# A change to a kernel

A Trainium2 kernel in Tile. Each change is traced through the code before it is run; then its result is given, and at the end why.

## The reference

~~~python
import jax, jax.numpy as jnp
from jax import lax
import numpy as np
D_MODEL = 1024
BATCH = 1
SEQ = 512
DEPTH = 1
CHUNK = 64
D_RNN = 1280
RNN_HEADS = 20
RNN_HEAD_DIM = D_RNN // RNN_HEADS
CONV_WIDTH = 4
LRU_C = 8.0
D_SGU = 1024
SGU_GROUPS = 8
SGU_GROUP_DIM = D_SGU // SGU_GROUPS
SGU_BLOCK = 128
N_BRANCH = 2
D_FF = 4 * D_MODEL
D_IN = 2 * D_RNN + 2 * D_SGU + N_BRANCH * D_MODEL
EPS = 1e-6
kernel_name = "hybrid_rglru_sgu_gated_encoder"
def rmsnorm(x, g):
    xf = x.astype(jnp.float32)
    y = xf * lax.rsqrt(jnp.mean(xf * xf, axis=-1, keepdims=True) + EPS)
    return (y * g.astype(jnp.float32)).astype(x.dtype)
def layernorm(x, g, b):
    xf = x.astype(jnp.float32)
    mu = jnp.mean(xf, axis=-1, keepdims=True)
    xc = xf - mu
    y = xc * lax.rsqrt(jnp.mean(xc * xc, axis=-1, keepdims=True) + EPS)
    return (y * g.astype(jnp.float32) + b.astype(jnp.float32)).astype(x.dtype)
def causal_depthwise_conv(x, w, b):
    s = x.shape[1]
    xp = jnp.pad(x, ((0, 0), (CONV_WIDTH - 1, 0), (0, 0)))
    y = b
    for k in range(CONV_WIDTH):
        y = y + xp[:, k:k + s, :] * w[k]
    return y
def rg_lru(x, w_a, b_a, w_x, b_x, lam):
    bsz, s, _ = x.shape
    xh = x.reshape(bsz, s, RNN_HEADS, RNN_HEAD_DIM)
    r = jax.nn.sigmoid(jnp.einsum('bshi,hij->bshj', xh, w_a) + b_a).reshape(bsz, s, D_RNN)
    i = jax.nn.sigmoid(jnp.einsum('bshi,hij->bshj', xh, w_x) + b_x).reshape(bsz, s, D_RNN)
    log_a = (-LRU_C * r.astype(jnp.float32)) * jax.nn.softplus(-lam.astype(jnp.float32))
    a = jnp.exp(log_a)
    norm = jnp.sqrt(-jnp.expm1(2.0 * log_a))
    u = norm * (i * x).astype(jnp.float32)
    def combine(left, right):
        a_l, b_l = left
        a_r, b_r = right
        return a_l * a_r, a_r * b_l + b_r
    _, h = lax.associative_scan(combine, (a, u), axis=1)
    return h.astype(x.dtype)
def spatial_gating(u, v, w_s, b_s, ln_g, ln_b):
    bsz, s, _ = u.shape
    nblk = s // SGU_BLOCK
    v = layernorm(v, ln_g, ln_b)
    vb = v.reshape(bsz, nblk, SGU_BLOCK, SGU_GROUPS, SGU_GROUP_DIM)
    chunk_id = jnp.arange(SGU_BLOCK) // CHUNK
    mask = (chunk_id[:, None] >= chunk_id[None, :]).astype(w_s.dtype)
    mixed = jnp.einsum('gts,bnsgc->bntgc', w_s * mask, vb)
    mixed = mixed + jnp.transpose(b_s)[None, None, :, :, None]
    return u * mixed.reshape(bsz, s, D_SGU)
def hybrid_layer(x, norm_mix_g, w_in, conv_w, conv_b, lru_w_a, lru_b_a, lru_w_x, lru_b_x,
                 lru_lambda, sgu_ln_g, sgu_ln_b, sgu_w_s, sgu_b_s, w_branch_a, w_branch_b,
                 w_out, norm_ffn_g, w_up, w_down):
    h = rmsnorm(x, norm_mix_g)
    proj = jnp.einsum('bsd,de->bse', h, w_in)
    cuts = np.cumsum([D_RNN, D_RNN, D_SGU, D_SGU, D_MODEL])
    x_rnn, g_rnn, u, v, gate_a, gate_b = jnp.split(proj, cuts, axis=-1)
    xr = causal_depthwise_conv(x_rnn, conv_w, conv_b)
    ya = rg_lru(xr, lru_w_a, lru_b_a, lru_w_x, lru_b_x, lru_lambda) * jax.nn.gelu(g_rnn)
    ya = jnp.einsum('bsr,rd->bsd', ya, w_branch_a)
    yb = spatial_gating(jax.nn.gelu(u), jax.nn.gelu(v), sgu_w_s, sgu_b_s, sgu_ln_g, sgu_ln_b)
    yb = jnp.einsum('bsc,cd->bsd', yb, w_branch_b)
    merged = jax.nn.sigmoid(gate_a) * ya + jax.nn.sigmoid(gate_b) * yb
    x = x + jnp.einsum('bsd,de->bse', merged, w_out)
    h2 = rmsnorm(x, norm_ffn_g)
    f = jnp.square(jax.nn.relu(jnp.einsum('bsd,df->bsf', h2, w_up)))
    return x + jnp.einsum('bsf,fd->bsd', f, w_down)
def setup_inputs(seed: int = 0) -> dict:
    key = jax.random.key(seed)
    ks = jax.random.split(key, 24)
    f32 = jnp.float32
    def nrm(k, shape, scale):
        return jax.random.normal(k, shape, f32) * scale
    a_c = jax.random.uniform(ks[7], (DEPTH, D_RNN), f32, 0.9, 0.999)
    a0 = a_c ** (1.0 / LRU_C)
    lru_lambda = jnp.log(a0) - jnp.log1p(-a0)
    return {
        "x": nrm(ks[0], (BATCH, SEQ, D_MODEL), 1.0),
        "norm_mix_g": 1.0 + nrm(ks[1], (DEPTH, D_MODEL), 0.02),
        "w_in": nrm(ks[2], (DEPTH, D_MODEL, D_IN), D_MODEL ** -0.5),
        "conv_w": nrm(ks[3], (DEPTH, CONV_WIDTH, D_RNN), CONV_WIDTH ** -0.5),
        "conv_b": nrm(ks[4], (DEPTH, D_RNN), 0.02),
        "lru_w_a": nrm(ks[5], (DEPTH, RNN_HEADS, RNN_HEAD_DIM, RNN_HEAD_DIM), RNN_HEAD_DIM ** -0.5),
        "lru_b_a": nrm(ks[6], (DEPTH, RNN_HEADS, RNN_HEAD_DIM), 0.02),
        "lru_w_x": nrm(ks[8], (DEPTH, RNN_HEADS, RNN_HEAD_DIM, RNN_HEAD_DIM), RNN_HEAD_DIM ** -0.5),
        "lru_b_x": nrm(ks[9], (DEPTH, RNN_HEADS, RNN_HEAD_DIM), 0.02),
        "lru_lambda": lru_lambda,
        "sgu_ln_g": 1.0 + nrm(ks[10], (DEPTH, D_SGU), 0.02),
        "sgu_ln_b": nrm(ks[11], (DEPTH, D_SGU), 0.02),
        "sgu_w_s": nrm(ks[12], (DEPTH, SGU_GROUPS, SGU_BLOCK, SGU_BLOCK), SGU_BLOCK ** -0.5),
        "sgu_b_s": 1.0 + nrm(ks[13], (DEPTH, SGU_GROUPS, SGU_BLOCK), 0.02),
        "w_branch_a": nrm(ks[14], (DEPTH, D_RNN, D_MODEL), D_RNN ** -0.5),
        "w_branch_b": nrm(ks[15], (DEPTH, D_SGU, D_MODEL), D_SGU ** -0.5),
        "w_out": nrm(ks[16], (DEPTH, D_MODEL, D_MODEL), D_MODEL ** -0.5),
        "norm_ffn_g": 1.0 + nrm(ks[17], (DEPTH, D_MODEL), 0.02),
        "w_up": nrm(ks[18], (DEPTH, D_MODEL, D_FF), D_MODEL ** -0.5),
        "w_down": nrm(ks[19], (DEPTH, D_FF, D_MODEL), D_FF ** -0.5),
        "final_norm_g": 1.0 + nrm(ks[20], (D_MODEL,), 0.02),
    }
def reference(x, norm_mix_g, w_in, conv_w, conv_b, lru_w_a, lru_b_a, lru_w_x, lru_b_x,
              lru_lambda, sgu_ln_g, sgu_ln_b, sgu_w_s, sgu_b_s, w_branch_a, w_branch_b,
              w_out, norm_ffn_g, w_up, w_down, final_norm_g):
    for l in range(DEPTH):
        x = hybrid_layer(x, norm_mix_g[l], w_in[l], conv_w[l], conv_b[l], lru_w_a[l], lru_b_a[l],
                         lru_w_x[l], lru_b_x[l], lru_lambda[l], sgu_ln_g[l], sgu_ln_b[l],
                         sgu_w_s[l], sgu_b_s[l], w_branch_a[l], w_branch_b[l], w_out[l],
                         norm_ffn_g[l], w_up[l], w_down[l])
    return rmsnorm(x, final_norm_g)
_first_inputs = setup_inputs
def setup_inputs(seed=0):
    import zlib
    import numpy as np
    out = dict(_first_inputs(seed))
    spreads = {}
    factors = {'norm_mix_g': 3.885,
     'lru_b_a': 60.502,
     'lru_b_x': 51.103,
     'sgu_ln_g': 36.175,
     'sgu_ln_b': 33.39,
     'sgu_b_s': 29.128,
     'norm_ffn_g': 14.147,
     'final_norm_g': 8.813,
     'conv_b': 7.129}
    for name, (base, spread) in spreads.items():
        noise = np.random.default_rng([zlib.crc32(name.encode()), seed]).standard_normal(out[name].shape)
        drawn = base * np.exp(spread * noise) if base else spread * noise
        out[name] = __import__('jax').numpy.asarray(drawn.astype(out[name].dtype))
    for name, factor in factors.items():
        out[name] = (out[name] * factor).astype(out[name].dtype)
    return out
_narrow_inputs = setup_inputs
def setup_inputs(seed=0):
    out = dict(_narrow_inputs(seed))
    wider = {'conv_b': 3.97,
     'lru_b_a': 4.02,
     'lru_b_x': 4.13,
     'sgu_ln_g': 4.03,
     'sgu_ln_b': 4.03,
     'sgu_b_s': 4.01,
     'final_norm_g': 3.35}
    for name, times in wider.items():
        mean = out[name].mean()
        out[name] = (mean + times * (out[name] - mean)).astype(out[name].dtype)
    return out
_drawn_inputs = setup_inputs
def setup_inputs(seed=0):
    import zlib
    import numpy as np
    out = dict(_drawn_inputs(seed))
    spreads = {}
    factors = {}
    for name, (base, spread) in spreads.items():
        noise = np.random.default_rng([zlib.crc32(name.encode()), seed]).standard_normal(out[name].shape)
        drawn = base * np.exp(spread * noise) if base else spread * noise
        out[name] = __import__('jax').numpy.asarray(drawn.astype(out[name].dtype))
    for name, factor in factors.items():
        out[name] = (out[name] * factor).astype(out[name].dtype)
    return out
~~~

## The kernel

This version passes the check below.

~~~python
from contextlib import ExitStack
import numpy as np
import concourse.bass as bass
import concourse.tile as tile
from concourse import mybir
from concourse.masks import make_identity
from concourse._compat import with_exitstack
F32 = mybir.dt.float32
F32R = mybir.dt.float32r
AF = mybir.ActivationFunctionType
ALU = mybir.AluOpType
P = 128
T = 512
D = 1024
KT = D // P
R = 1280
RT = R // P
NB = T // P
G = 8
FF = 4096
NCH = 4
FT = FF // NCH // P
EPS = 1e-6
UB = 8
WARM = 10
ORDER = (
    "gb0 x0 gb1 g0 gb2 x1 gb3 g1 gb4 x2 bb0 g2 bb1 x3 gb5 g3 bb2 x4 gb6 g4 bb3 x5 gb7 g5 bb4 x6 ga0 g6 "
    "bb5 x7 ga1 g7 bb6 x8 ga2 g8 bb7 x9 ga3 g9 ga4 ga5 ga6 ga7 ba0 ba1 ba2 ba3 ba4 ba5 ba6 ba7"
)
ORDER = [(s[:-1], int(s[-1])) for s in ORDER.split()]
C_GMIX = 0
C_GFFN = C_GMIX + KT
C_CW = C_GFFN + KT
C_CB = C_CW + 4 * RT
C_BA = C_CB + RT
C_BX = C_BA + RT
C_LAM = C_BX + RT
C_BS = C_LAM + RT
NPAR = C_BS + G
PRODUCTS = ("p1", "p2", "p5", "p6", "p3", "p7", "p4")
HK = KT // 2
HT = T // 2
AHEAD = 120
def mlp_steps():
    steps = [("up", 0, j) for j in range(FT)]
    for c in range(NCH):
        more = [("up", c + 1, j) for j in range(FT)] if c + 1 < NCH else []
        for q in PRODUCTS:
            steps.append(("dn", c, q))
            steps += more[:1]
            more = more[1:]
        steps += more
    return steps
@with_exitstack
def trunk(ctx: ExitStack, tc: tile.TileContext, xT, wall, wdn, lruw, wsT, par, ln, out):
    nc = tc.nc
    n_units = wall.shape[0]
    const = ctx.enter_context(tc.tile_pool(name="const", bufs=1))
    wp = ctx.enter_context(tc.tile_pool(name="wp", bufs=3))
    ps_stack = ExitStack()
    ps = ps_stack.enter_context(tc.tile_pool(name="ps", bufs=8, space=bass.MemoryType.PSUM, reuse_waits="tile"))
    x_stack, t_stack = ExitStack(), ExitStack()
    xp = x_stack.enter_context(tc.tile_pool(name="xp", bufs=24, side="right", reuse_waits="tile"))
    tp = t_stack.enter_context(tc.tile_pool(name="tp", bufs=52, reuse_waits="tile"))
    def t2(name, dt=F32, shape=None):
        return tp.tile(shape or [P, T], dt, tag="t2", name=name)
    def tx(name, dt=F32):
        return xp.tile([P, T], dt, tag="tx", name=name)
    def psum(name):
        return ps.tile([P, T], F32, tag="ps", name=name)
    par_sb = const.tile([P, NPAR], F32, name="par_sb")
    def pc(i):
        return par_sb[:, i : i + 1]
    ones = const.tile([P, P], F32, name="ones")
    nc.vector.memset(ones, 1.0 / D)
    warm = psum("warm")
    for _ in range(WARM):
        nc.tensor.matmul(warm[:, 0:P], ones, ones, start=True, stop=True)
    eps_t = const.tile([P, 1], F32, name="eps_t")
    nc.vector.memset(eps_t, EPS)
    first_table = const.tile([P, 1], F32, name="first_table")
    nc.scalar.activation(first_table, eps_t, AF.Sqrt)
    def split(src, hi, lo, scale=None):
        if scale is None:
            nc.scalar.activation(hi, src, AF.Copy)
            nc.vector.tensor_tensor(out=lo, in0=src, in1=hi.bitcast(F32), op=ALU.subtract)
        else:
            nc.scalar.activation(hi, src, AF.Copy, scale=scale)
            nc.vector.scalar_tensor_tensor(
                out=lo, in0=src, scalar=scale, in1=hi.bitcast(F32), op0=ALU.mult, op1=ALU.subtract
            )
    def parts(name, src, scale=None, shape=None, new=None):
        if new is None:
            hi, lo = t2(f"{name}h", F32R, shape), t2(f"{name}l", F32R, shape)
        else:
            hi, lo = new(f"{name}h", F32R), new(f"{name}l", F32R)
        split(src, hi, lo, scale)
        return hi, lo
    now = [0]
    due = {}
    mp = [None]
    def later(n, fn):
        due.setdefault(now[0] + n, []).append(fn)
    def tick():
        now[0] += 1
        for fn in due.pop(now[0], []):
            fn()
    n_first = n_units - NCH * FT
    items = [("u", u) for u in range(n_first)]
    steps = mlp_steps()
    for s in steps:
        if s[0] == "up":
            items.append(("u", n_first + s[1] * FT + s[2]))
        else:
            items += [("d", s[1], s[2], h) for h in range(2)]
    raws, ready, summed = {}, {}, set()
    dn_raw = {}
    pos = [0]
    def load_item(n, pieces=1):
        if n >= len(items) or items[n][0] != "u" or n in raws:
            return
        u = items[n][1]
        raws[n] = wp.tile([P, UB * P], F32, tag="wraw", name=f"wraw{u}")
        w = UB * P // pieces
        for i in range(pieces):
            nc.sync.dma_start(out=raws[n][:, i * w : (i + 1) * w], in_=wall[u][:, i * w : (i + 1) * w])
    def load_down(c, j):
        if c >= NCH:
            return
        q, h = ("b11", "b21", "b12", "b22")[j // 2], j % 2
        t = dn_raw[c, q, h] = mp[0].tile([P, 2 * T], F32, tag="raw", name=f"raw{c}{q}{h}", bufs=8)
        nc.sync.dma_start(out=t, in_=wdn[c, j])
    def sum_item(n):
        if n >= len(items) or items[n][0] != "d" or n in summed:
            return
        summed.add(n)
        _, c, q, h = items[n]
        terms = {
            "p5": ("b12", "b12", "b11"), "p6": ("b12", "b22", "b12"), "p7": ("b11", "b12", "b11"), "p4": ("b21", "b21", "b12")
        }.get(q)
        if terms:
            out_, in0, in1 = (dn_raw[c, x, h] for x in terms)
            nc.vector.tensor_tensor(out=out_, in0=in0, in1=in1, op=ALU.subtract)
    def by_dma(n):
        kind = items[n][0]
        return n >= n_first and (kind == "u" or (items[n][1] == NCH - 1 and items[n][2] in ("p2", "p6", "p3", "p4")))
    def split_item(n, pieces=1):
        if n >= len(items) or n in ready:
            return
        hi = wp.tile([P, UB * P], F32R, tag="whi", name=f"whi{n}", bufs=4)
        lo = wp.tile([P, UB * P], F32R, tag="wlo", name=f"wlo{n}", bufs=4)
        if items[n][0] == "u":
            src = raws.pop(n)
        else:
            _, c, q, h = items[n]
            sum_item(n)
            src = dn_raw[c, {"p1": "b11", "p2": "b21", "p5": "b12", "p6": "b12", "p3": "b22", "p7": "b11", "p4": "b21"}[q], h]
        if by_dma(n):
            nc.scalar.activation(hi, src, AF.Copy)
            nc.scalar.activation(lo, hi.bitcast(F32), AF.Copy, scale=-1.0)
            nc.gpsimd.dma_start(out=lo, in_=src, accum_op=ALU.add)
        else:
            w = UB * P // pieces
            for i in range(pieces):
                sl = slice(i * w, (i + 1) * w)
                split(src[:, sl], hi[:, sl], lo[:, sl])
        ready[n] = (hi, lo)
    def item():
        n = pos[0]
        pos[0] += 1
        ready.pop(n - 1, None)
        ahead = 3 if n < n_first - 1 else 4
        for i in range(ahead):
            split_item(n + i)
        for i in range(ahead, ahead + 2):
            sum_item(n + i)
        for i in range(ahead, 6):
            load_item(n + i)
        return ready[n]
    block = [UB, None]
    def blocks(n=1):
        if block[0] == UB:
            block[:] = [0, item()]
        sl = slice(block[0] * P, (block[0] + n) * P)
        block[0] += n
        return block[1][0][:, sl], block[1][1][:, sl]
    def mm3(acc, lhs, rhs, start, stop):
        nc.tensor.matmul(acc, lhs[0], rhs[0], start=start, stop=False)
        nc.tensor.matmul(acc, lhs[0], rhs[1], start=False, stop=False)
        nc.tensor.matmul(acc, lhs[1], rhs[0], start=False, stop=stop)
    def col_tile(name, mov):
        acc = psum(name)
        n = len(mov)
        for k in range(n):
            mm3(acc, blocks(), mov[k], k == 0, k == n - 1)
        return acc
    xts = [t2(f"xt{k}") for k in range(KT)]
    def load_x(k):
        nc.sync.dma_start(out=xts[k], in_=xT[k])
    nc.sync.dma_start(out=par_sb, in_=par)
    load_x(0)
    load_item(0, 2)
    load_x(1)
    load_x(2)
    load_item(1)
    load_x(3)
    load_x(4)
    load_item(2)
    for k in range(5, KT):
        load_x(k)
    xg = [None] * KT
    ssq = t2("ssq")
    def x_in(k):
        xg[k] = parts(f"xg{k}", xts[k], pc(C_GMIX + k), new=tx)
    def x_sq(k):
        if k == 0:
            nc.gpsimd.tensor_tensor(out=ssq, in0=xts[k], in1=xts[k], op=ALU.mult)
        else:
            sq = t2(f"sq{k}")
            nc.scalar.activation(sq, xts[k], AF.Square)
            nc.gpsimd.tensor_tensor(out=ssq, in0=ssq, in1=sq, op=ALU.add)
    with tc.manual_schedule():
        x_in(0)
        split_item(0, 2)
    r_tok = const.tile([P, NB], F32, name="r_tok")
    r_b = const.tile([P, T], F32, name="r_b")
    def rms_in():
        ms_t = psum("ms_t")
        for b in range(NB):
            nc.tensor.matmul(
                ms_t[:, 2 * b : 2 * b + 2], ssq[:, b * P : (b + 1) * P], ones[:, 0:2], start=True, stop=True
            )
        ms_b = psum("ms_b")
        nc.tensor.matmul(ms_b, ones, ssq, start=True, stop=True)
        nc.scalar.activation(
            r_tok, ms_t[:, 0 : 2 * NB].rearrange("p (b c) -> p b c", c=2)[:, :, 0], AF.Sqrt, bias=eps_t
        )
        nc.scalar.activation(r_b, ms_b, AF.Sqrt, bias=eps_t)
        nc.vector.reciprocal(r_tok, r_tok)
        nc.vector.reciprocal(r_b, r_b)
    def tok_half(name, h, mid=None):
        acc = [psum(f"{name}{h}_{b}") for b in range(NB)]
        for k in range(KT):
            if mid is not None:
                mid(k)
            w = blocks(4)
            for i, (wi, xi) in enumerate(((0, 0), (1, 0), (0, 1))):
                for b in range(NB):
                    nc.tensor.matmul(
                        acc[b], xg[k][xi][:, b * P : (b + 1) * P], w[wi],
                        start=k == 0 and i == 0, stop=k == KT - 1 and i == 2,
                    )
            if k % 2:
                tick()
        return acc
    def first(k):
        if k + 1 < KT:
            x_in(k + 1)
        if k < 6:
            x_sq(k)
        if k == 4:
            x_sq(6)
            x_sq(7)
        if k == KT - 1:
            rms_in()
    v_t = [[t2(f"v{b}_{h}") for h in range(2)] for b in range(NB)]
    u_t = [[tx(f"u{b}_{h}") for h in range(2)] for b in range(NB)]
    stats = const.tile([P, NB, 2, 6], F32, name="stats")
    mv = const.tile([P, NB, 2], F32, name="mv")
    rstd = const.tile([P, NB], F32, name="rstd")
    def v_out(h, acc):
        for b in range(NB):
            nc.scalar.activation(v_t[b][h], acc[b], AF.Gelu_apprx_tanh, scale=r_tok[:, b : b + 1])
            nc.vector.bn_stats(out=stats[:, b, h, :], in_=v_t[b][h])
    def v_stats():
        for b in range(NB):
            nc.vector.bn_aggr(out=mv[:, b, :], in_=stats[:, b, :, :].rearrange("p a c -> p (a c)"))
        nc.scalar.activation(rstd, mv[:, :, 1], AF.Sqrt, bias=eps_t)
        nc.vector.reciprocal(rstd, rstd)
    def u_out(h, acc):
        for b in range(NB):
            nc.scalar.activation(u_t[b][h], acc[b], AF.Gelu_apprx_tanh, scale=r_tok[:, b : b + 1])
    ln_sb = [[None, None], [None, None]]
    ws = []
    lw = []
    ident = const.tile([P, P], F32, name="ident")
    def side_loads():
        for i in range(2):
            for h in range(2):
                t = ln_sb[i][h] = t2(f"ln{i}_{h}")
                nc.scalar.dma_start(out=t, in_=ln[i : i + 1, h * T : (h + 1) * T].partition_broadcast(P))
        make_identity(nc, ident)
    def ws_in(i):
        raw = t2(f"wsr{i}")
        nc.scalar.dma_start(out=raw, in_=wsT[:, i * T : (i + 1) * T])
        nc.gpsimd.memset(raw.rearrange("p (g t) -> p g t", t=P)[64:128, :, 0:64], 0.0)
        later(1, lambda: ws.append(parts(f"ws{i}", raw)))
    def lw_in(i):
        raw = t2(f"lwr{i}")
        nc.scalar.dma_start(out=raw, in_=lruw[:, i * T : (i + 1) * T])
        later(1, lambda: lw.append(parts(f"lw{i}", raw)))
    def lru_block(j, n):
        s = (j % 2) * 2 + n
        return tuple(a[:, s * P : (s + 1) * P] for a in lw[j // 2])
    sp = const.tile([P, RT], F32, name="sp")
    ea = const.tile([P, RT], F32, name="ea")
    q = const.tile([P, RT], F32, name="q")
    q2 = const.tile([P, RT], F32, name="q2")
    cneg = const.tile([P, RT], F32, name="cneg")
    cpos = const.tile([P, RT], F32, name="cpos")
    def decay():
        lam = wp.tile([P, RT], F32, tag="wraw", name="lam")
        nc.sync.dma_start(out=lam, in_=par[:, C_LAM : C_LAM + RT])
        nc.scalar.activation(ea, lam, AF.Abs)
        nc.scalar.activation(ea, ea, AF.Exp, scale=-1.0)
        nc.vector.tensor_scalar(out=q, in0=ea, scalar1=2.0, scalar2=None, op0=ALU.add)
        nc.vector.reciprocal(q, q)
        nc.vector.tensor_tensor(out=q, in0=q, in1=ea, op=ALU.mult)
        nc.vector.tensor_tensor(out=q2, in0=q, in1=q, op=ALU.mult)
        nc.vector.memset(sp, 1.0 / 17.0)
        for n in range(15, 0, -2):
            nc.vector.tensor_tensor(out=sp, in0=sp, in1=q2, op=ALU.mult)
            nc.vector.tensor_scalar(out=sp, in0=sp, scalar1=1.0 / n, scalar2=None, op0=ALU.add)
        nc.vector.tensor_tensor(out=sp, in0=sp, in1=q, op=ALU.mult)
        nc.vector.tensor_scalar(out=q, in0=lam, scalar1=-1.0, scalar2=0.0, op0=ALU.mult, op1=ALU.max)
        nc.vector.scalar_tensor_tensor(out=sp, in0=sp, scalar=2.0, in1=q, op0=ALU.mult, op1=ALU.add)
        nc.vector.tensor_scalar(out=cneg, in0=sp, scalar1=-8.0, scalar2=None, op0=ALU.mult)
        nc.vector.tensor_scalar(out=cpos, in0=sp, scalar1=8.0, scalar2=None, op0=ALU.mult)
    vn = {}
    def norm_v(g):
        h, c0 = divmod(g * P, T)
        t = t2(f"vn{g}", F32, [P, NB, P])
        for b in range(NB):
            nc.vector.tensor_scalar(
                out=t[:, b, :], in0=v_t[b][h][:, c0 : c0 + P], scalar1=mv[:, b, 0:1], scalar2=rstd[:, b : b + 1],
                op0=ALU.subtract, op1=ALU.mult,
            )
        gl, bl = (ln_sb[i][h][:, c0 : c0 + P].unsqueeze(1).broadcast_to([P, NB, P]) for i in range(2))
        nc.vector.tensor_tensor(out=t, in0=t, in1=gl, op=ALU.mult)
        nc.vector.tensor_tensor(out=t, in0=t, in1=bl, op=ALU.add)
        vn[g] = parts(f"vn{g}", t, None, [P, NB, P])
    yb = [None] * G
    def mix(g):
        h, c0 = divmod(g * P, T)
        wg = tuple(a[:, (g % 4) * P : (g % 4 + 1) * P] for a in ws[g // 4])
        acc = psum(f"mix{g}")
        mm3(acc, wg, vn.pop(g), True, True)
        ybt = t2(f"ybt{g}", F32, [P, NB, P])
        for b in range(NB):
            nc.vector.scalar_tensor_tensor(
                out=ybt[:, b, :], in0=acc[:, b * P : (b + 1) * P], scalar=pc(C_BS + g),
                in1=u_t[b][h][:, c0 : c0 + P], op0=ALU.add, op1=ALU.mult,
            )
        def turn():
            tr = psum(f"ybT{g}")
            for b in range(NB):
                nc.tensor.transpose(tr[:, b * P : (b + 1) * P], ybt[:, b, :], ident)
            yb[g] = parts(f"yb{g}", tr)
        later(2, turn)
    acc = tok_half("v", 0, first)
    v_out(0, acc)
    later(1, side_loads)
    later(2, decay)
    later(3, lambda: ws_in(0))
    acc = tok_half("v", 1)
    v_out(1, acc)
    v_stats()
    for g in range(G):
        later(1 + g - g // 4, lambda g=g: norm_v(g))
    later(1, lambda: ws_in(1))
    later(5, lambda: lw_in(0))
    acc = tok_half("u", 0)
    u_out(0, acc)
    acc = tok_half("u", 1)
    u_out(1, acc)
    for g in range(G):
        later(1 + g, lambda g=g: mix(g))
    h_t, ya = [None] * RT, [None] * RT
    def x_out(j, acc):
        xrp = tp.tile([P, T + 4], F32, tag="xrp", name=f"xrp{j}", bufs=2)
        nc.gpsimd.memset(xrp[:, 0:4], 0.0)
        nc.vector.tensor_tensor(out=xrp[:, 4:], in0=acc, in1=r_b, op=ALU.mult)
        xr = t2(f"xr{j}")
        nc.vector.tensor_scalar(
            out=xr, in0=xrp[:, 1 : 1 + T], scalar1=pc(C_CW + j), scalar2=pc(C_CB + j), op0=ALU.mult, op1=ALU.add
        )
        for k in range(1, 4):
            nc.vector.scalar_tensor_tensor(
                out=xr, in0=xrp[:, 1 + k : 1 + k + T], scalar=pc(C_CW + k * RT + j), in1=xr, op0=ALU.mult, op1=ALU.add
            )
        ya_, yb_ = t2(f"xra{j}", F32R), t2(f"xrb{j}", F32R)
        lo_h, hi_h = slice(0, 64), slice(64, P)
        nc.scalar.activation(ya_[lo_h], xr[lo_h], AF.Copy)
        nc.scalar.activation(yb_[hi_h], xr[hi_h], AF.Copy)
        nc.vector.tensor_tensor(out=ya_[hi_h], in0=xr[lo_h], in1=ya_[lo_h].bitcast(F32), op=ALU.subtract)
        nc.vector.tensor_tensor(out=yb_[lo_h], in0=xr[hi_h], in1=yb_[hi_h].bitcast(F32), op=ALU.subtract)
        xs = (ya_, yb_)
        if j % 2 == 0 and j + 2 < RT:
            lw_in(j // 2 + 1)
        later(4, lambda: lru_gates(j, xr, xs))
    def lru_gates(j, xr, xs):
        acc = [psum(f"gate{j}_{n}") for n in range(2)]
        for n in range(2):
            w = lru_block(j, n)
            nc.tensor.matmul(acc[n], w[0], xs[n], start=True, stop=False)
            nc.tensor.matmul(acc[n], w[1], xs[n], start=False, stop=True)
        rg, ig = t2(f"rg{j}"), t2(f"ig{j}")
        lo_h, hi_h = slice(0, 64), slice(64, P)
        for dst, n, src, o, c in (
            (rg, 0, lo_h, lo_h, C_BA), (rg, 1, hi_h, hi_h, C_BA), (ig, 0, hi_h, lo_h, C_BX), (ig, 1, lo_h, hi_h, C_BX)
        ):
            nc.scalar.activation(dst[o], acc[n][src], AF.Sigmoid, bias=par_sb[o, c + j : c + j + 1])
        a, s, w = t2(f"a{j}"), t2(f"s{j}"), t2(f"w{j}")
        nc.scalar.activation(a, rg, AF.Exp, scale=cneg[:, j : j + 1])
        nc.scalar.activation(s, rg, AF.Tanh, scale=cpos[:, j : j + 1])
        nc.scalar.activation(w, a, AF.Square)
        nc.gpsimd.tensor_tensor(out=ig, in0=ig, in1=xr, op=ALU.mult)
        later(1, lambda: lru_norm(j, ig, a, s, w))
    def lru_norm(j, ig, a, s, w):
        nc.vector.scalar_tensor_tensor(out=w, in0=w, scalar=1.0, in1=s, op0=ALU.add, op1=ALU.mult)
        nc.scalar.activation(w, w, AF.Sqrt)
        later(1, lambda: lru_scan(j, ig, a, w))
    def lru_scan(j, ig, a, w):
        nc.vector.tensor_tensor(out=w, in0=w, in1=ig, op=ALU.mult)
        h_t[j] = t2(f"h{j}")
        nc.vector.tensor_tensor_scan(out=h_t[j], data0=a, data1=w, initial=0.0, op0=ALU.mult, op1=ALU.add)
    def g_out(j, acc):
        gr = t2(f"gr{j}")
        nc.vector.tensor_tensor(out=gr, in0=acc, in1=r_b, op=ALU.mult)
        nc.scalar.activation(gr, gr, AF.Gelu_apprx_tanh)
        def prod():
            nc.vector.tensor_tensor(out=gr, in0=gr, in1=h_t[j], op=ALU.mult)
            ya[j] = parts(f"ya{j}", gr)
        later(5, prod)
    sig = {}
    mg = [None] * KT
    def gate_out(kind, j, acc):
        gs = sig[kind, j] = t2(f"{kind}s{j}")
        nc.vector.tensor_tensor(out=gs, in0=acc, in1=r_b, op=ALU.mult)
        nc.scalar.activation(gs, gs, AF.Sigmoid)
    def branch_b_out(j, acc):
        gs = sig["gb", j]
        nc.vector.tensor_tensor(out=gs, in0=acc, in1=gs, op=ALU.mult)
    def branch_a_out(j, acc):
        gs = sig["ga", j]
        nc.vector.tensor_tensor(out=gs, in0=acc, in1=gs, op=ALU.mult)
        nc.vector.tensor_tensor(out=gs, in0=gs, in1=sig["gb", j], op=ALU.add)
        mg[j] = parts(f"mg{j}", gs)
    for kind, j in ORDER:
        acc = col_tile(f"{kind}{j}", {"bb": yb, "ba": ya}.get(kind, xg))
        if kind == "x":
            x_out(j, acc)
        elif kind == "g":
            g_out(j, acc)
        elif kind == "bb":
            branch_b_out(j, acc)
        elif kind == "ba":
            branch_a_out(j, acc)
        else:
            gate_out(kind, j, acc)
        tick()
    x_stack.close()
    x2p = ctx.enter_context(tc.tile_pool(name="x2p", bufs=24, side="right", reuse_waits="tile"))
    def t2x(name, dt=F32):
        return x2p.tile([P, T], dt, tag="t2x", name=name)
    x2, x2g = [], []
    ssq2 = t2("ssq2")
    for j in range(KT):
        xt = t2x(f"xres{j}")
        nc.scalar.dma_start(out=xt, in_=xT[j])
        acc = col_tile(f"o{j}", mg)
        nc.vector.tensor_tensor(out=xt, in0=acc, in1=xt, op=ALU.add)
        x2g.append(parts(f"x2{j}", xt, pc(C_GFFN + j), new=t2x))
        x2.append(xt)
        if j == 0:
            nc.scalar.activation(ssq2, xt, AF.Square)
        else:
            sq = t2(f"sqb{j}")
            nc.scalar.activation(sq, xt, AF.Square)
            nc.gpsimd.tensor_tensor(out=ssq2, in0=ssq2, in1=sq, op=ALU.add)
        tick()
    r2_b = const.tile([P, T], F32, name="r2_b")
    def rms_ffn():
        ms2 = pe.tile([P, T], F32, tag="e", name="ms2")
        nc.tensor.matmul(ms2, ones, ssq2, start=True, stop=True)
        nc.scalar.activation(r2_b, ms2, AF.Sqrt, bias=eps_t)
        nc.vector.reciprocal(r2_b, r2_b)
    later(1, rms_ffn)
    xk = [[None, None] for _ in range(NB)]
    def turn_x2(b, h):
        tr = pe.tile([P, T], F32, tag="e", name=f"x2T{b}_{h}")
        for i in range(HK):
            nc.tensor.transpose(tr[:, i * P : (i + 1) * P], x2[h * HK + i][:, b * P : (b + 1) * P], ident)
        xk[b][h] = mp[0].tile([P, T], F32, tag="xk", name=f"xk{b}_{h}", bufs=2 * NB)
        nc.scalar.activation(xk[b][h], tr, AF.Copy)
    made = [0] * NCH
    def up_out(c, j, name, acc):
        a = a_[c]
        made[c] += 1
        kh, kk = divmod(j, HK)
        if kk == 0:
            t = mp[0].tile([P, 2, HK, HT], F32, tag="fa", name=name, bufs=4)
            a[f"a1{kh + 1}"], a[f"a2{kh + 1}"] = t[:, 0], t[:, 1]
            a[kh] = t
        t = a[kh][:, :, kk, :]
        nc.vector.scalar_tensor_tensor(
            out=t, in0=acc.rearrange("p (a t) -> p a t", a=2), scalar=0.0,
            in1=r2_b.rearrange("p (a t) -> p a t", a=2), op0=ALU.max, op1=ALU.mult,
        )
        nc.scalar.activation(t, t, AF.Square)
    def up(c, j):
        acc = pu.tile([P, T], F32, tag="up", name=f"up{c}_{j}")
        for k in range(KT):
            mm3(acc, blocks(), x2g[k], k == 0, k == KT - 1)
        if c == 0:
            later(1, lambda: up_out(c, j, f"f{c}_{j}", acc))
            later(1, lambda: turn_x2(*divmod(j, 2)))
        else:
            up_out(c, j, f"f{c}_{j}", acc)
        load_down(*divmod(c * FT + j, FT))
        tick()
    def factor(c, q):
        a = a_[c]
        if q in ("p5", "p6"):
            a["s" + q[1]] = mp[0].tile([P, HK, HT], F32, tag="fs", name=f"s{c}{q}", bufs=2)
        for out_, in0, in1, op in {
            "p5": [("s5", "a21", "a22", ALU.add)],
            "p6": [("s6", "s5", "a11", ALU.subtract)],
            "p3": [("a12", "a12", "s6", ALU.subtract)],
            "p7": [("a11", "a11", "a21", ALU.subtract)],
        }.get(q, []):
            nc.vector.tensor_tensor(out=a[out_], in0=a[in0], in1=a[in1], op=op)
        src = a[{"p1": "a11", "p2": "a12", "p5": "s5", "p6": "s6", "p3": "a12", "p7": "a11", "p4": "a22"}[q]]
        hi, lo = (mp[0].tile([P, HK, HT], F32R, tag=f"f{x}", name=f"f{x}{c}{q}", bufs=2) for x in "hl")
        split(src, hi, lo)
        return hi, lo
    fac, bank = {}, {}
    def ahead_of(i):
        for s in steps[i + 1 :]:
            if s[0] == "dn":
                c, q = s[1:]
                if (c, q) not in fac and made[c] >= (HK if q == "p1" else FT):
                    fac[c, q] = factor(c, q)
                return
    def down(i, c, q, done):
        if (c, q) not in fac:
            fac[c, q] = factor(c, q)
        k = {"p1": "d", "p6": "d", "p7": "d", "p4": "d", "p2": "e", "p5": "e", "p3": "e"}[q]
        first = q in ("p1", "p2", "p5")
        if first:
            bank[k] = [(pd if k == "d" else pe).tile([P, T], F32, tag=k, name=f"{q}{c}_{j}") for j in range(2)]
        w = [item(), None]
        fh, fl = fac.pop((c, q))
        def mm(j, h):
            for kk in range(2 * h, 2 * h + 2):
                lhs = tuple(x[:, kk, j * P : (j + 1) * P] for x in (fh, fl))
                rhs = tuple(x[:, (kk - 2 * h) * T : (kk - 2 * h + 1) * T] for x in w[h])
                for n, (li, ri) in enumerate(((0, 0), (0, 1), (1, 0))):
                    nc.tensor.matmul(
                        bank[k][j], lhs[li], rhs[ri], start=first and kk == 0 and n == 0,
                        stop=kk == HK - 1 and n == 2, skip_group_check=True,
                    )
        mm(0, 0)
        mm(1, 0)
        w[1] = item()
        mm(0, 1)
        mm(1, 1)
        ahead_of(i)
        th, nh = {"p1": (0, 0), "p2": (0, 0), "p5": (1, 1), "p6": (0, 1), "p3": (0, 1), "p7": (1, 1), "p4": (1, 0)}[q]
        for j in range(2):
            x = xk[2 * th + j][nh]
            with tc.high_priority(offset=AHEAD):
                nc.vector.tensor_tensor(out=x, in0=bank[k][j], in1=x, op=ALU.add)
        done(q)
    gfin = [None]
    s3 = const.tile([P, NB, 2], F32, name="s3")
    r3 = const.tile([P, NB], F32, name="r3")
    def square(b, h):
        sq = mp[0].tile([P, T], F32, tag="fs", name=f"sqc{b}_{h}", bufs=2)
        nc.scalar.activation(sq, xk[b][h], AF.Square, accum_out=s3[:, b, h : h + 1])
    def finish(b):
        nc.vector.tensor_tensor(out=r3[:, b : b + 1], in0=s3[:, b, 0:1], in1=s3[:, b, 1:2], op=ALU.add)
        nc.scalar.activation(r3[:, b : b + 1], r3[:, b : b + 1], AF.Sqrt, bias=eps_t, scale=1.0 / D)
        nc.vector.reciprocal(r3[:, b : b + 1], r3[:, b : b + 1])
        for h in range(2):
            o = mp[0].tile([P, T], F32, tag="fa", name=f"o{b}_{h}", bufs=4)
            nc.vector.scalar_tensor_tensor(
                out=o, in0=xk[b][h], scalar=r3[:, b : b + 1], in1=gfin[0][:, h * T : (h + 1) * T],
                op0=ALU.mult, op1=ALU.mult,
            )
            (nc.sync, nc.scalar)[h].dma_start(out=out[b * P : (b + 1) * P, h * T : (h + 1) * T], in_=o)
    def last(q):
        for b, h in {"p2": [(0, 0), (1, 0)], "p3": [(0, 1), (1, 1)], "p7": [(2, 1), (3, 1)], "p4": [(2, 0), (3, 0)]}.get(q, []):
            square(b, h)
        for b in {"p3": (0, 1), "p4": (2, 3)}.get(q, ()):
            finish(b)
    t_stack.close()
    ps_stack.close()
    pd = ctx.enter_context(tc.tile_pool(name="pd", bufs=2, space=bass.MemoryType.PSUM, reuse_waits="tile"))
    pe = ctx.enter_context(tc.tile_pool(name="pe", bufs=4, space=bass.MemoryType.PSUM, reuse_waits="tile"))
    pu = ctx.enter_context(tc.tile_pool(name="pu", bufs=2, space=bass.MemoryType.PSUM, reuse_waits="tile"))
    mp[0] = ctx.enter_context(tc.tile_pool(name="mp", bufs=1, reuse_waits="tile"))
    gfin[0] = mp[0].tile([P, D], F32, tag="gfin", name="gfin")
    nc.scalar.dma_start(out=gfin[0], in_=ln[2:3, :].partition_broadcast(P))
    a_ = [{} for _ in range(NCH)]
    for i, step in enumerate(steps):
        if step[0] == "up":
            up(*step[1:])
            ahead_of(i)
        else:
            down(i, *step[1:], last if step[1] == NCH - 1 else lambda q: None)
    assert pos[0] == len(items) and block[0] == UB
def _blocks(w, cols):
    k = w.shape[0] // P
    return [w[i * P : (i + 1) * P, c : c + P] for c in cols for i in range(k)]
def _layout(i):
    w_in, w_a, w_b, w_o, w_up, w_dn = (
        np.asarray(i[n])[0] for n in ("w_in", "w_branch_a", "w_branch_b", "w_out", "w_up", "w_down")
    )
    o_g, o_u, o_v, o_ga, o_gb = R, 2 * R, 2 * R + D, 2 * R + 2 * D, 2 * R + 3 * D
    bl = []
    for o in (o_v, o_u):
        for h in range(2):
            for k in range(KT):
                bl += [w_in[k * P : (k + 1) * P, o + h * T + c * P : o + h * T + (c + 1) * P] for c in range(4)]
    srcs = {"x": (w_in, 0), "g": (w_in, o_g), "ga": (w_in, o_ga), "gb": (w_in, o_gb), "bb": (w_b, 0), "ba": (w_a, 0)}
    for kind, j in ORDER:
        w, o = srcs[kind]
        bl += _blocks(w, [o + j * P])
    bl += _blocks(w_o, range(0, D, P))
    bl += _blocks(w_up, range(0, FF, P))
    wall = np.stack(bl).reshape(-1, UB, P, P).transpose(0, 2, 1, 3).reshape(-1, P, UB * P)
    wdn = w_dn.reshape(NCH, 2, 2, 2, P, 2, T).transpose(0, 1, 5, 2, 4, 3, 6).reshape(NCH, 2, 2, 2, P, 2 * T)
    wdn = wdn.transpose(0, 2, 1, 3, 4, 5).reshape(NCH, 8, P, 2 * T)
    lruw = np.zeros((P, 2 * RT, P), np.float32)
    for n, name in enumerate(("lru_w_a", "lru_w_x")):
        w = np.asarray(i[name])[0]
        for j in range(RT):
            for s in (slice(0, 64), slice(64, P)):
                lruw[s, 2 * j, n * 64 : n * 64 + 64] = w[2 * j]
                lruw[s, 2 * j + 1, 64 - n * 64 : P - n * 64] = w[2 * j + 1]
    def cols(a):
        return np.asarray(a).reshape(-1, P).T
    par = np.concatenate(
        [
            cols(i["norm_mix_g"]), cols(i["norm_ffn_g"]), cols(i["conv_w"]),
            cols(i["conv_b"]), cols(i["lru_b_a"]), cols(i["lru_b_x"]), cols(i["lru_lambda"]), cols(i["sgu_b_s"]),
        ],
        axis=1,
    )
    return {
        "xT": np.asarray(i["x"])[0].T.reshape(KT, P, T),
        "wall": wall,
        "wdn": wdn,
        "lruw": lruw.reshape(P, -1),
        "wsT": np.asarray(i["sgu_w_s"])[0].transpose(2, 0, 1).reshape(P, -1),
        "par": par,
        "ln": np.concatenate([np.asarray(i["sgu_ln_g"]), np.asarray(i["sgu_ln_b"]), np.asarray(i["final_norm_g"])[None]], axis=0),
    }
def kernel(**inputs):
    import concourse.bacc as bacc
    from concourse.bass_utils import run_bass_kernel_spmd
    nc = bacc.Bacc("TRN2", target_bir_lowering=False, num_devices=1)
    arrays, args = {}, []
    for name, a in _layout(inputs).items():
        a = np.ascontiguousarray(a)
        arrays[f"in_{name}"] = a
        args.append(nc.dram_tensor(f"in_{name}", a.shape, mybir.dt.from_np(a.dtype), kind="ExternalInput").ap())
    args.append(nc.dram_tensor("out_y", (T, D), F32, kind="ExternalOutput").ap())
    with tile.TileContext(nc, schedule_with_timeline_sim=True) as tc:
        trunk(tc, *args)
    r = run_bass_kernel_spmd(nc, [arrays], core_ids=[0])
    return np.asarray(r.results[0]["out_y"])[None]
~~~

## The check

Each version is built for the chip and then run in the instruction-level simulator with its race detector on. The run must end, and the outputs must be finite and agree with the reference within bounds. A version can fail by a data race, a semaphore race, a deadlock, NaN or inf, wrong values, a read of memory that it has not written, or a refusal by the build. The simulator fills memory that was never written with NaN and refuses most reads of bytes that still belong to an earlier tile. Tile gives a tile its slot at its first write; tiles of one tag take their slots in the order in which the code first writes them, while other ready work may be reordered; a deadlock over slots is found when the kernel is built.

## Change 1, to the kernel above

~~~diff
--- before.py
+++ after.py
@@ -45,10 +45,15 @@
     steps = [("up", 0, j) for j in range(FT)]
     for c in range(NCH):
         more = [("up", c + 1, j) for j in range(FT)] if c + 1 < NCH else []
-        for q in PRODUCTS:
+        order = PRODUCTS if c + 1 < NCH else ("p2", "p1") + PRODUCTS[2:]
+        for q in order:
+            if c + 2 == NCH and q == "p4":
+                steps += more
+                more = []
             steps.append(("dn", c, q))
-            steps += more[:1]
-            more = more[1:]
+            n = 2 if c + 2 == NCH and q == "p3" else 1
+            steps += more[:n]
+            more = more[n:]
         steps += more
     return steps
 @with_exitstack
@@ -59,6 +64,9 @@
     wp = ctx.enter_context(tc.tile_pool(name="wp", bufs=3))
     ps_stack = ExitStack()
     ps = ps_stack.enter_context(tc.tile_pool(name="ps", bufs=8, space=bass.MemoryType.PSUM, reuse_waits="tile"))
+    padp = ctx.enter_context(tc.tile_pool(name="padp", bufs=1, side="right"))
+    pad = padp.tile([P, 8], F32, name="pad")
+    nc.vector.memset(pad, 0.0)
     x_stack, t_stack = ExitStack(), ExitStack()
     xp = x_stack.enter_context(tc.tile_pool(name="xp", bufs=24, side="right", reuse_waits="tile"))
     tp = t_stack.enter_context(tc.tile_pool(name="tp", bufs=52, reuse_waits="tile"))
@@ -165,15 +173,22 @@
                 sl = slice(i * w, (i + 1) * w)
                 split(src[:, sl], hi[:, sl], lo[:, sl])
         ready[n] = (hi, lo)
+    prep = [None]
+    def ahead_of(n, whole):
+        if prep[0] is not None:
+            prep[0](n, whole)
     def item():
         n = pos[0]
         pos[0] += 1
         ready.pop(n - 1, None)
         ahead = 3 if n < n_first - 1 else 4
-        for i in range(ahead):
-            split_item(n + i)
-        for i in range(ahead, ahead + 2):
-            sum_item(n + i)
+        for i in range(7):
+            if i < ahead:
+                ahead_of(n + i, True)
+                split_item(n + i)
+            else:
+                ahead_of(n + i, False)
+                sum_item(n + i)
         for i in range(ahead, 6):
             load_item(n + i)
         return ready[n]
@@ -519,7 +534,11 @@
             up_out(c, j, f"f{c}_{j}", acc)
         load_down(*divmod(c * FT + j, FT))
         tick()
-    def factor(c, q):
+    fsum, fac, bank = set(), {}, {}
+    def factor_sum(c, q):
+        if (c, q) in fsum:
+            return
+        fsum.add((c, q))
         a = a_[c]
         if q in ("p5", "p6"):
             a["s" + q[1]] = mp[0].tile([P, HK, HT], F32, tag="fs", name=f"s{c}{q}", bufs=2)
@@ -530,27 +549,26 @@
             "p7": [("a11", "a11", "a21", ALU.subtract)],
         }.get(q, []):
             nc.vector.tensor_tensor(out=a[out_], in0=a[in0], in1=a[in1], op=op)
-        src = a[{"p1": "a11", "p2": "a12", "p5": "s5", "p6": "s6", "p3": "a12", "p7": "a11", "p4": "a22"}[q]]
+    def factor(c, q):
+        if (c, q) in fac:
+            return
+        factor_sum(c, q)
+        src = a_[c][{"p1": "a11", "p2": "a12", "p5": "s5", "p6": "s6", "p3": "a12", "p7": "a11", "p4": "a22"}[q]]
         hi, lo = (mp[0].tile([P, HK, HT], F32R, tag=f"f{x}", name=f"f{x}{c}{q}", bufs=2) for x in "hl")
         split(src, hi, lo)
-        return hi, lo
-    fac, bank = {}, {}
-    def ahead_of(i):
-        for s in steps[i + 1 :]:
-            if s[0] == "dn":
-                c, q = s[1:]
-                if (c, q) not in fac and made[c] >= (HK if q == "p1" else FT):
-                    fac[c, q] = factor(c, q)
-                return
-    def down(i, c, q, done):
-        if (c, q) not in fac:
-            fac[c, q] = factor(c, q)
+        fac[c, q] = (hi, lo)
+    def hidden(n, whole):
+        if n < len(items) and items[n][0] == "d" and items[n][3] == 0:
+            c, q = items[n][1:3]
+            if made[c] >= (HK if q == "p1" else FT):
+                (factor if whole else factor_sum)(c, q)
+    def down(c, q, done):
         k = {"p1": "d", "p6": "d", "p7": "d", "p4": "d", "p2": "e", "p5": "e", "p3": "e"}[q]
         first = q in ("p1", "p2", "p5")
         if first:
             bank[k] = [(pd if k == "d" else pe).tile([P, T], F32, tag=k, name=f"{q}{c}_{j}") for j in range(2)]
         w = [item(), None]
-        fh, fl = fac.pop((c, q))
+        fh, fl = fac[c, q]
         def mm(j, h):
             for kk in range(2 * h, 2 * h + 2):
                 lhs = tuple(x[:, kk, j * P : (j + 1) * P] for x in (fh, fl))
@@ -565,7 +583,6 @@
         w[1] = item()
         mm(0, 1)
         mm(1, 1)
-        ahead_of(i)
         th, nh = {"p1": (0, 0), "p2": (0, 0), "p5": (1, 1), "p6": (0, 1), "p3": (0, 1), "p7": (1, 1), "p4": (1, 0)}[q]
         for j in range(2):
             x = xk[2 * th + j][nh]
@@ -590,7 +607,7 @@
             )
             (nc.sync, nc.scalar)[h].dma_start(out=out[b * P : (b + 1) * P, h * T : (h + 1) * T], in_=o)
     def last(q):
-        for b, h in {"p2": [(0, 0), (1, 0)], "p3": [(0, 1), (1, 1)], "p7": [(2, 1), (3, 1)], "p4": [(2, 0), (3, 0)]}.get(q, []):
+        for b, h in {"p1": [(0, 0), (1, 0)], "p3": [(0, 1), (1, 1)], "p7": [(2, 1), (3, 1)], "p4": [(2, 0), (3, 0)]}.get(q, []):
             square(b, h)
         for b in {"p3": (0, 1), "p4": (2, 3)}.get(q, ()):
             finish(b)
@@ -603,12 +620,12 @@
     gfin[0] = mp[0].tile([P, D], F32, tag="gfin", name="gfin")
     nc.scalar.dma_start(out=gfin[0], in_=ln[2:3, :].partition_broadcast(P))
     a_ = [{} for _ in range(NCH)]
-    for i, step in enumerate(steps):
+    prep[0] = hidden
+    for step in steps:
         if step[0] == "up":
             up(*step[1:])
-            ahead_of(i)
-        else:
-            down(i, *step[1:], last if step[1] == NCH - 1 else lambda q: None)
+        else:
+            down(*step[1:], last if step[1] == NCH - 1 else lambda q: None)
     assert pos[0] == len(items) and block[0] == UB
 def _blocks(w, cols):
     k = w.shape[0] // P
~~~

### Trace

1. The diff, hunk by hunk.
 - `mlp_steps`: chunk 3 runs `p2, p1, p5, p6, p3, p7, p4`. In chunk 2, two ups follow `p3` and the remaining up goes before `p4`.
 - `padp`/`pad`: a new right-side tile [128, 8], memset once.
 - `item()`: one loop over i = 0..6 calls `ahead_of`, then `split_item` (i < ahead) or `sum_item` (the rest). Sums formerly reached i = ahead and ahead+1.
 - `factor` is cut into `factor_sum` (tag `fs`, in-place a12 and a11) and `factor` (tags `fh`, `fl`), both idempotent. `hidden` replaces the old `ahead_of`. `fac` is no longer popped.
 - `last`: the squares of (0,0) and (1,0) move from `p2` to `p1`.
 - The main loop sets `prep[0] = hidden`.

2. Space for `pad`. In bytes per partition:
 - `const`: 416 + 512 + 512 + 2048 + 2048 + 192 + 6·64 + 7·32 = 6336.
 - `wp`: 3·4096 + 8·4096 = 45056.
 - `tp`: 52·2048 + 2·2080 = 110656.
 - `xp`: 49152.
 The sum is 211200, and `pad` adds 32. The Trainium skill's SBUF page leaves about 208 KiB, 212992 bytes, so it fits. `mp` is 32768 + 16384 + 32768 + 8192 + 16384 + 4096 = 110592, within what `tp` gave back. `padp` opens before `xp` on the right side and closes after it, so the stack order holds.

3. Step and item order. For c = 2, chunk 3's ups 0..3 follow p1, p2, p5 and p6; ups 4 and 5 follow p3; up 6 follows p7; `if c + 2 == NCH and q == "p4"` puts up 7 before p4. All eight are issued, in the order of `wall`. `items` is built from `steps`, so indices stay consistent. At p2 of chunk 3, `made[3]` is 8, so `factor` runs there and `fac[c, q]` has its key.

4. Swapping p1 and p2. p2 opens bank set `e` and p1 opens `d`. p5 opens a fresh `e` tile pair, p6 adds to p1's `d`, and p3 adds to p5's `e`. Both p1 and p2 add into (0,0) and (1,0), so these are complete after the second of them, which is now p1. The move in `last` matches that.

5. Are `fh`/`fl` slots (bufs=2) deadlocked by the longer view? In chunk 3, at n = p1h1, `p6h0` is n+3, so `factor(3,"p6")` is traced between p1's two halves and needs p1's slot. Its write waits for p1's later matmuls. Those matmuls need p1's factor and the weight item p1h1, both already split, and banks already opened. Nothing they need lies behind p6's split, so there is no cycle. The `fs` order is s5, s6, then the squares of (0,0) and (1,0); the readers of s5 and s6 are traced before those squares, so this also drains.

6. In-place activations. `a12 = a12 - s6` (p3) must follow p2's split. In chunk 3, p3h0 lies 8 items after p2h0, so with a reach of 6 the split comes first. `a11 = a11 - a21` (p7) must follow p1's split and s6; p7 lies further off, and the loop visits items in ascending order. s6 is its own tile, so making it early leaves s5 intact for p5's split. This side closes.

7. In-place weights. The terms of `sum_item` for p5 and p6 are:
 - p5: `("b12", "b12", "b11")`, that is b12 ← b12 − b11
 - p6: `("b12", "b22", "b12")`, that is b12 ← b22 − b12
 `split_item` for p5 and for p6 both take `b12` as source. Can p6's sum be traced before p5's split of the same half?
 Formerly the sums covered n+4 and n+5. With no ups between, p5h0 and p6h0 are 2 items apart. When p6h0 stood at n+5, p5h0 stood at n+3, and the split loop had already run it. The old reach was exactly safe.
 The new loop reaches n+6. Then p5h0 can stand at n+4, summed but not split.

8. Hand run for chunk 3, whose items are p2h0 (n), p2h1 (n+1), p1h0 (n+2), p1h1 (n+3), p5h0 (n+4), p5h1 (n+5), p6h0 (n+6). At `item()` for p2h0, ahead is 4.
 - i = 0..3: p2 and p1 are split.
 - i = 4: `sum_item` of p5h0 makes b12h0 = b12 − b11.
 - i = 5: the same for h1.
 - i = 6: `sum_item` of p6h0 makes b12h0 = b22 − (b12 − b11).
 At `item()` for p2h1, i = 3 is p5h0. `split_item` calls `sum_item`, which returns at `n in summed`, then splits `dn_raw[3,"b12",0]`, already p6's matrix. In that call i = 6 is p6h1, whose sum overwrites b12h1 before p5h1 is split at the next item.
 `by_dma` does not rescue it: p5 is not in its list, and any read of b12 traced after the write sees the new value. Dependencies follow traced order, so the tracker enforces the wrong order without a race.

9. Does anything stop the early sum? `dn_raw[3,"b22",h]` and `b12` exist in Python, because `load_down(3, 4..7)` ran in ups 4..7, all before p4 of chunk 2. The `made` gate guards only `hidden`, not `sum_item`. So the wrong order is traced on every schedule.

10. Other chunks. In chunks 0 to 2 an up separates p5 and p6, so p5h0 to p6h0 is 3 items; when p6h0 is at n+6, p5h0 is at n+3 and split. The pair p6 → p4 on b12 is further apart, and p7's sum only reads b12 after p6's. Only chunk 3's p5 is harmed.

11. Raw slots. Chunk 3's last loads wait for p4 of chunk 2 to free b21 and b12. Those splits are traced before any consumer of b22 in chunk 3, so the wait ends. No unwritten read or build refusal appears on this path.

12. Size of the error. p5 of chunk 3 multiplies s5 by b22 − b12 + b11 where b12 − b11 is due. It adds to (1,1) and, through p3's bank, to (0,1). That covers the right half of the columns for every token, with an error as large as one Strassen product of one FFN quarter. The FFN input is scaled by `norm_ffn_g`, about 14, so the term is not small beside the residual. Values stay finite.

13. Weighing: the p6 sum overwriting b12 before p5's split is certain on every schedule, and the slot questions closed without a cycle. The forecast is a run that ends with finite but wrong outputs.

Verdict before the run: it gives wrong values (chance of passing: 3 in 100).

### Result

The version gave wrong values.

~~~text
output 0 (1, 512, 1024): relative error 8.174e-01 (under 2e-2 is asked for); farthest at (0, 365, 608): -34.27052307128906 for 13.4562349319458
~~~

## Trying a fix

Steps 7 and 8 found this: `for i in range(7)` lets `sum_item` run `p6`'s sum on `b12` before `p5` is split in chunk 3. Position (0, 365, 608) lies in quarter (1,1), where `p5` adds; 8.174e-01 is its relative error. `sum_item` needs its old reach.

~~~diff
--- before.py
+++ after.py
@@ -189,5 +189,6 @@
             else:
                 ahead_of(n + i, False)
-                sum_item(n + i)
+                if i < ahead + 2:
+                    sum_item(n + i)
         for i in range(ahead, 6):
             load_item(n + i)
~~~

With `ahead` 4, `sum_item` stops at n+5. When `p6` stands there in chunk 3, the same half of `p5` is n+3 and already split in that loop. The factor preparation keeps its reach of n+6; its in-place sums on `a12` and `a11` lie at least 8 items behind the splits they must follow. No tile or byte is added, and the failing version already built and ran to its end. A second value fault hidden by this one is the remaining risk. Chance of passing: 94 in 100.

The patched version passed the check.

The run confirms that capping `sum_item` at n+5 gives right values, with no slot deadlock when the kernel is built and no race in the simulator; the patched version was not run on a chip. The patch cures the fault. It gives up only the weight sums at n+6; the factor preparation keeps its reach, and the new step order, `pad` and the moved squares stay. No run tested those hunks singly. One sentence of the try misreads the message: 8.174e-01 is the relative error of the whole output, not of position (0, 365, 608). There the values −34.27 and 13.46 differ by about 47.7, which is about 3.5 times the size of the second.

## Why change 1 failed

The rule is that an in-place sum of a shared buffer must be traced after the split that reads its previous value. It comes from the code: `sum_item` overwrites `b12` for `p5` and again for `p6`, and the tracker keeps whatever order was traced. The original limit `range(ahead, ahead + 2)` protected these lines, even with no up between the two. The program itself computed the wrong product, so a chip would be harmed too (not run).

The trace in hindsight. Steps 7 and 8 decided it: reach n+6 against two items of distance. Step 8 is false in a detail: "i = 4: `sum_item` of p5h0 makes b12h0 = b12 − b11" and "i = 5: the same for h1". Those sums were already made at p4h0 (its n+6) and p4h1 of chunk 2, so both calls at p2h0 return at once; the p6 overwrite at i = 6 stands. Of the splits it puts at p2h0, only p1h1's is new there. Step 3's "so `factor` runs there" is late in the same way, and harmlessly: p2's factor was already traced at p4h0 of chunk 2, where p2h0 is n+2 and `made[3]` is 8. The space total 211200, the 8 items from p2h0 to p3h0 and the p5 to p6 distance of 3 in chunks 0 to 2 recount correctly. The patched version keeps the factor reach, and its passing run bears out step 5: the `fh`/`fl` slots do not deadlock.

To carry over. When a lookahead that writes buffers in place is lengthened or the step order loses its spacers, compare its reach with the distance between two writers of one buffer and check that the first value's reader is traced before the second write.
